# A change to a kernel

A Trainium2 kernel in Tile. Each change is traced through the code before it is run; then its result is given, and at the end why.

## The inputs

From the reference program:

~~~python
D_MODEL = 1024
BATCH = 1
SEQ = 1024
DEPTH = 1
DEC_BATCH = 1
DEC_SEQ = 32
PAST_LEN = 1024
CHUNK = 64
Q_BLOCK = 128
N_HEADS_A = D_MODEL // 256
HEAD_DIM_A = 64
V_DIM_A = 2 * HEAD_DIM_A
QK_WIDTH = N_HEADS_A * 2 * HEAD_DIM_A
WIDTH_A = N_HEADS_A * V_DIM_A
WIDTH_B = D_MODEL - WIDTH_A
A_COLS = 2 * QK_WIDTH + WIDTH_A
IN_COLS = A_COLS + 2 * WIDTH_B
CONV_WIDTH = 31
CONV_PAD = CONV_WIDTH - 1
D_FF = 4 * D_MODEL
N_BUCKETS = 32
MAX_DISTANCE = 128
EPS = 1e-6
NEG_INF = -1e30
kernel_name = 'hymba_diffattn_conformer_stream_step'
_drawn_inputs = setup_inputs
def setup_inputs(seed: int = 0) -> dict:
    key = jax.random.key(seed)
    ks = jax.random.split(key, 24)
    n = jax.random.normal
    f = jnp.float32
    H = N_HEADS_A
    return {
        'x_prompt': n(ks[0], (BATCH, SEQ, D_MODEL), f),
        'x_sample': n(ks[1], (DEC_BATCH, DEC_SEQ, D_MODEL), f),
        'cache_k': n(ks[2], (DEPTH, DEC_BATCH, PAST_LEN, H, 2 * HEAD_DIM_A), f),
        'cache_v': n(ks[3], (DEPTH, DEC_BATCH, PAST_LEN, H, V_DIM_A), f),
        'state_conv': 0.5 * n(ks[4], (DEPTH, DEC_BATCH, CONV_PAD, WIDTH_B), f),
        'rel_bias': 0.5 * n(ks[5], (N_BUCKETS, H), f),
        'ln1_g': 1.0 + 0.05 * n(ks[6], (DEPTH, D_MODEL), f),
        'w_in': n(ks[7], (DEPTH, D_MODEL, IN_COLS), f) * D_MODEL ** -0.5,
        'lambda_q1': 0.1 * n(ks[8], (DEPTH, HEAD_DIM_A), f),
        'lambda_k1': 0.1 * n(ks[9], (DEPTH, HEAD_DIM_A), f),
        'lambda_q2': 0.1 * n(ks[10], (DEPTH, HEAD_DIM_A), f),
        'lambda_k2': 0.1 * n(ks[11], (DEPTH, HEAD_DIM_A), f),
        'subln_g': 1.0 + 0.05 * n(ks[12], (DEPTH, V_DIM_A), f),
        'w_dw': n(ks[13], (DEPTH, CONV_WIDTH, WIDTH_B), f) * CONV_WIDTH ** -0.5,
        'b_dw': 0.02 * n(ks[14], (DEPTH, WIDTH_B), f),
        'conv_ln_g': 1.0 + 0.05 * n(ks[15], (DEPTH, WIDTH_B), f),
        'conv_ln_b': 0.02 * n(ks[16], (DEPTH, WIDTH_B), f),
        'w_out': n(ks[17], (DEPTH, WIDTH_A + WIDTH_B, D_MODEL), f) * (WIDTH_A + WIDTH_B) ** -0.5,
        'ln2_g': 1.0 + 0.05 * n(ks[18], (DEPTH, D_MODEL), f),
        'w_up': n(ks[19], (DEPTH, D_MODEL, D_FF), f) * D_MODEL ** -0.5,
        'w_down': n(ks[20], (DEPTH, D_FF, D_MODEL), f) * D_FF ** -0.5,
        'ln_f_g': 1.0 + 0.05 * n(ks[21], (D_MODEL,), f),
    }
def setup_inputs(seed=0):
    import zlib
    import numpy as np
    out = dict(_drawn_inputs(seed))
    spreads = {}
    factors = {'lambda_k1': 8.0, 'lambda_q2': 8.0, 'b_dw': 4.026, 'conv_ln_b': 7.218}
    for name, (base, spread) in spreads.items():
        noise = np.random.default_rng([zlib.crc32(name.encode()), seed]).standard_normal(out[name].shape)
        drawn = base * np.exp(spread * noise) if base else spread * noise
        out[name] = __import__('jax').numpy.asarray(drawn.astype(out[name].dtype))
    for name, factor in factors.items():
        out[name] = (out[name] * factor).astype(out[name].dtype)
    return out
~~~

## The kernel

This version passes the check below. Parts that the changes do not touch are left out, as marked.

~~~python
from collections import deque
from contextlib import ExitStack
import concourse.bass as bass
import concourse.tile as tile
from concourse import mybir
from concourse._compat import with_exitstack
F32 = mybir.dt.float32
F32R = mybir.dt.float32r
AF = mybir.ActivationFunctionType
ALU = mybir.AluOpType
AX = mybir.AxisListType
P = 128
D = 1024
KC = D // P
NT = 1024
NS = 32
TOK = NT + NS
H = 4
HD = 64
VD = 128
WB = 512
DFF = 4096
CW = 31
PAD = CW - 1
EPS = 1e-6
BIG = 1e30
LAM_INIT = 0.2
HT, GW = TOK // 2, TOK // 4
GRP = ((0, 256), (256, 272), (528, 272), (800, 256))
TT = [(P * j, P) for j in range(8)] + [(NT, NS)]
XSET = ((0, 1), (2, 3, 4), (5, 6), (7, 8))
AGRP = ((0, 384), (384, 384), (768, 288))
ORDER, ATT_RATE = "a0b1cd23", 3
LN_RATE, LN_AT, TAIL_RATE = 2, 69, 1
C_ID, C_SC, C_M, C_CUT, C_J, C_OH, C_SS, C_END = 0, 128, 192, 194, 0, 128, 512, 640
@with_exitstack
def hybrid_step(ctx: ExitStack, tc: tile.TileContext, t):
    nc = tc.nc
    PS = bass.MemoryType.PSUM
    cp = ctx.enter_context(tc.tile_pool(name="cp", bufs=1))
    bigp = ctx.enter_context(tc.tile_pool(name="bigp", bufs=8))
    tTp = ctx.enter_context(tc.tile_pool(name="tTp", bufs=2))
    act = [ctx.enter_context(tc.tile_pool(name=f"act{i}", bufs=4)) for i in range(2)]
    pps = ExitStack()
    psS = pps.enter_context(tc.tile_pool(name="psS", bufs=2, space=PS))
    psM = pps.enter_context(tc.tile_pool(name="psM", bufs=2, space=PS))
    psT = pps.enter_context(tc.tile_pool(name="psT", bufs=2, space=PS))
    dram = ctx.enter_context(tc.tile_pool(name="dram", bufs=1, space=bass.MemoryType.DRAM))
    dma = nc.sync.dma_start
# ... lines 50 to 52 left out
    def split(pool, raw, kc, n, eng=None):
        hi = pool.tile([P, kc, n], F32R, tag="whi", name="whi")
        nc.scalar.activation(hi[:], raw, AF.Copy)
        lo = pool.tile([P, kc, n], F32R, tag="wlo", name="wlo")
        (eng or nc.vector).tensor_tensor(lo[:], raw, hi[:].bitcast(F32), ALU.subtract)
        return hi, lo
    def load_block(w, c0, ks=range(KC), eng=None, early=False):
        r = {}
        rp, rt = (tTp, "tT") if early else (rawp, "raw")
        for q in range(0, len(ks), 4):
            kk = ks[q : q + 4]
            n = len(kk)
            raw = rp.tile([P, 4, P], F32, tag=rt, name="raw")
            dma(raw[:, :n], w[P * kk[0] : P * kk[0] + P * n, c0 : c0 + P].rearrange("(c p) n -> p c n", p=P))
            hi, lo = split(wp, raw[:, :n], n, P, eng)
            for c, k in enumerate(kk):
                r[k] = (hi[:, c, :], lo[:, c, :])
        return r
    def products(out, w, ks, cols, xh, xl, k_outer=False):
        seq = [(a, b, k) for a, b in ((0, xh), (0, xl), (1, xh)) for k in ks]
        if k_outer:
            seq.sort(key=lambda e: ks.index(e[2]))
        for i, (a, b, k) in enumerate(seq):
            nc.tensor.matmul(out, w[k][a][:, cols], b[k], start=i == 0, stop=i == len(seq) - 1)
    bg = deque()
    def tick(n):
        for _ in range(n):
            if bg:
                bg.popleft()()
    cst = cp.tile([P, C_CUT], F32, tag="cst", name="cst")
    mhalf = cp.tile([P, 4], F32, tag="mhalf", name="mhalf")
    ones = cp.tile([P, 1], F32, tag="ones", name="ones")
# ... lines 85 to 87 left out
    def act_tiles(nm):
        return [
            [[act[th].tile([P, 4, HT], F32R, tag="q", name=f"{nm}{p}{kh}{th}") for th in range(2)] for kh in range(2)]
            for p in "hl"
        ]
    def act_groups(hi, lo):
        return [
            [[a[k // 4][c0 // HT][:, k % 4, c0 % HT : c0 % HT + n] for k in range(KC)] for a in (hi, lo)]
            for c0, n in GRP
        ]
    def act_cols(a, k, c0, n):
        r = []
        for th in range(2):
            b0, b1 = max(c0, HT * th), min(c0 + n, HT * th + HT)
            if b0 < b1:
                r.append((a[k // 4][th][:, k % 4, b0 - HT * th : b1 - HT * th], b0 - c0, b1 - b0))
        return r
    x2 = [None] * KC
    ph1 = ExitStack()
    accp = ph1.enter_context(tc.tile_pool(name="accp", bufs=1))
    up_ = ph1.enter_context(tc.tile_pool(name="up", bufs=2))
    w4 = ph1.enter_context(tc.tile_pool(name="w4", bufs=5))
    w2 = ph1.enter_context(tc.tile_pool(name="w2", bufs=4))
    vp = ph1.enter_context(tc.tile_pool(name="vp", bufs=2))
    ldp = ph1.enter_context(tc.tile_pool(name="ldp", bufs=2))
    stp = ph1.enter_context(tc.tile_pool(name="stp", bufs=2))
    d0p = ph1.enter_context(tc.tile_pool(name="d0p", bufs=1))
    rawp = ph1.enter_context(tc.tile_pool(name="rawp", bufs=2))
    wp = ph1.enter_context(tc.tile_pool(name="wp", bufs=4))
    sm = ph1.enter_context(tc.tile_pool(name="sm", bufs=4))
    def small_params():
        cs2 = tTp.tile([P, C_END], F32, tag="tT", name="cs2")
        dma(cs2[:], t["cst2"])
        rows = tTp.tile([P, 640], F32, tag="tT", name="rows")
# ... lines 122 to 127 left out
        st = ldp.tile([P, WB], F32, tag="ld", name="st")
        dma(st[0:PAD, :], t["state_conv"][0, 0])
        ps = psT.tile([P, 512], F32, tag="tp", name="pprm")
# ... lines 131 to 134 left out
        pcol = cp.tile([P, 21], F32, tag="pcol", name="pcol")
# ... lines 136 to 138 left out
        wdw = cp.tile([P, 4, 48], F32, tag="wdw", name="wdw")
# ... lines 140 to 144 left out
        st2 = cp.tile([P, 4, 32], F32, tag="st2", name="st2")
# ... lines 146 to 148 left out
        lq = w2.tile([P, 4, HD], F32, tag="w2", name="lq")
        for i, nm in enumerate(("lambda_q1", "lambda_k1", "lambda_q2", "lambda_k2")):
            dma(lq[:, i, :], t[nm].broadcast_to([P, HD]))
        ld = sm.tile([P, 4], F32, tag="ld", name="ld", bufs=1)
# ... lines 153 to 157 left out
        neglam = cp.tile([P, 2], F32, tag="neglam", name="neglam")
# ... lines 159 to 163 left out
        rb = sm.tile([32, H], F32, tag="rb", name="rb", bufs=1)
        dma(rb[:], t["rel_bias"])
        pb = psT.tile([P, 512], F32, tag="tp", name="pbv")
        nc.tensor.matmul(pb[0:H, 0:384], rb[:], cs2[0:32, C_OH : C_OH + 384], start=True, stop=True)
        bv = w2.tile([H, 384], F32, tag="w2", name="bv")
        nc.vector.tensor_copy(bv[:], pb[0:H, 0:384])
        bvd = dram.tile([H, 384], F32, tag="bvd", name="bvd")
        dma(bvd[:], bv[:])
        hk = w4.tile([P, H, 256], F32, tag="w4", name="hk")
        hs = w2.tile([64, 2, 160], F32, tag="w2", name="hs")
# ... lines 174 to 179 left out
        nbd = dram.tile([H, P, 256], F32, tag="nbd", name="nbd")
        for h2 in range(2):
            pn = psT.tile([P, 512], F32, tag="tp", name="pn")
# ... lines 183 to 186 left out
            nb = w2.tile([P, 2, 256], F32, tag="w2", name="nb")
# ... lines 188 to 190 left out
        pn = psT.tile([P, 512], F32, tag="tp", name="pn2")
# ... lines 192 to 194 left out
        sb = w2.tile([P, 2, 160], F32, tag="w2", name="sb")
        nc.vector.tensor_copy(sb[:].rearrange("p h k -> p (h k)"), pn[:, 0:320])
        sbd = dram.tile([P, 2, 160], F32, tag="sbd", name="sbd")
# ... lines 198 to 202 left out
    def x_load(j):
        c0, n = TT[j]
        xts[j] = w4.tile([P, D], F32, tag="w4", name="xt")
        dma(xts[j][:n], x_p[c0 : c0 + n] if n == P else x_s)
    XT = []
    xTd = dram.tile([P, KC, TOK], F32, tag="xTd", name="xTd")
    rss = {}
    def x_stat(j):
        c0, n = TT[j]
        ss = sm.tile([P, 1], F32, tag="ss", name="ss")
        if j < 2:
            nc.vector.tensor_tensor_reduce(
                ac[:n, j % 4, 0:D], xts[j][:n], xts[j][:n], 1.0, 0.0, ALU.mult, ALU.add, ss[:n]
            )
        else:
            nc.scalar.activation(ac[:n, j % 4, 0:D], xts[j][:n], AF.Square, accum_out=ss[:n])
        rss[j] = sm.tile([P, 1], F32, tag="rs", name="rs")
        nc.vector.tensor_scalar(rss[j][:n], ss[:n], 1.0 / D, EPS, ALU.mult, ALU.add)
        nc.gpsimd.tensor_tensor(rss[j][:n], rss[j][:n], mhalf[:n, 0:1], ALU.pow)
    def x_group(g):
        tiles = XSET[g]
        c0 = TT[tiles[0]][0]
        w = sum(TT[j][1] for j in tiles)
        for k in range(0, KC, 2):
            ps = psS.tile([P, 2, 512], F32, tag="S", name="pst")
# ... lines 228 to 233 left out
            for kk in range(2):
                if g == 0:
                    XT.append(bigp.tile([P, TOK], F32, tag="big", name="xT"))
                nc.scalar.activation(XT[k + kk][:, c0 : c0 + w], ps[:, kk, 0:w], AF.Copy)
        pr = psT.tile([P, 512], F32, tag="tp", name="prx")
# ... lines 239 to 243 left out
        for k in range(KC):
            hf = w2.tile([P, 512], F32, tag="w2", name="hfx")[:, 0:w]
# ... lines 246 to 259 left out
    def dense(w, kind, ix, g, k_outer=False):
        c0, n = GRP[g]
        pt = psM.tile([P, 512], F32, tag="mm", name="pm")
        ps = pt[:, 0:n]
        products(ps, w, range(KC), slice(0, P), *hx[g], k_outer=k_outer)
        if kind == "b":
            if g == 0:
                u2s[ix] = up_.tile([P, 1116], F32, tag="u2", name="u2")
# ... lines 268 to 280 left out
        elif kind == "q":
            if g == 0:
                kq["q", ix] = kq_tiles()
                qbs[ix] = vp.tile([P, 2, NS], F32, tag="qb", name="qb", bufs=3)
# ... lines 285 to 295 left out
        else:
            if g == 0:
                tT[kind, ix] = tTp.tile([P, TOK], F32, tag="tT", name="tT")
            nc.scalar.activation(tT[kind, ix][:, c0 : c0 + n], ps, AF.Copy)
    def natural(src, ps, half):
        for s in range(4):
            c0 = 512 * half + P * s
            nc.tensor.transpose(ps[:, P * s : P * s + P], src[:, c0 : c0 + P], ident)
    def kq_tiles():
        return [bigp.tile([P, TOK], F32R, tag="big", name=nm) for nm in ("kqh", "kql")]
    def kq_split(src):
        hi, lo = kq_tiles()
        nc.scalar.activation(hi[:, 0:NT], src[:, 0:NT], AF.Copy)
        nc.vector.tensor_tensor(lo[:, 0:NT], src[:, 0:NT], hi[:, 0:NT].bitcast(F32), ALU.subtract)
        return hi, lo
    late = deque()
    def k_out(ix, kT, half):
        ps = psM.tile([P, 512], F32, tag="mm", name="pk")
        st = stp.tile([P, 4, P], F32, tag="st", name="stk")
        if half < 2:
            natural(kT, ps, half)
            nc.scalar.activation(st[:].rearrange("p j d -> p (j d)"), ps[:], AF.Copy)
            dma(t["o_k_prompt"][0, 0, 512 * half : 512 * half + 512, ix, :].rearrange("(j p) d -> p j d", p=P), st[:])
        else:
            nc.tensor.transpose(ps[0:NS, 0:P], kT[:, NT:TOK], ident)
            nc.scalar.activation(st[0:NS, 0, :], ps[0:NS, 0:P], AF.Copy)
            dma(t["o_k_sample"][0, 0, :, ix, :], st[0:NS, 0, :])
    def dense_end(kind, ix):
        if kind == "a":
# ... lines 325 to 327 left out
            ps = psM.tile([P, 512], F32, tag="mm", name="pco")
            nc.tensor.transpose(ps[0:PAD, 0:P], u2[:, 1024:1054], ident)
            nc.tensor.transpose(ps[0:PAD, P : 2 * P], u2[:, 1086:1116], ident)
            co = stp.tile([32, 256], F32, tag="st", name="co")
# ... lines 332 to 343 left out
        elif kind == "k":
            kT = tT.pop(("k", ix))
            kq["k", ix] = kq_split(kT)
            kns[ix] = vp.tile([P, NS], F32, tag="kns", name="kns", bufs=3)
            nc.vector.tensor_copy(kns[ix][:], kT[:, NT:TOK])
            late.extend([lambda half=half: k_out(ix, kT, half) for half in range(3)])
        elif kind == "v":
            vT = tT.pop(("v", ix))
            nbs[ix] = vp.tile([P, 256], F32, tag="nb", name="nb")
            dma(nbs[ix][:], nbd[ix])
            Vh[ix] = vp.tile([P, 8, P], F32, tag="V", name="V")
            for half in range(2):
                ps = psM.tile([P, 512], F32, tag="mm", name="pv")
                natural(vT, ps, half)
                nc.scalar.activation(Vh[ix][:, 4 * half : 4 * half + 4, :], ps[:].rearrange("p (j d) -> p j d", j=4), AF.Copy)
            ps = psM.tile([P, 512], F32, tag="mm", name="pv2")
            nc.tensor.transpose(ps[0:NS, 0:P], vT[:, NT:TOK], ident)
            vn[ix] = vp.tile([NS, P], F32, tag="vn", name="vn")
# ... lines 362 to 364 left out
    NY, NE = 543, 558
    d0s = {}
    def conv_step(cb, j):
# ... lines 368 to 374 left out
        elif j == 16:
            d0s[cb] = d0p.tile([P, NE], F32, tag="d0", name="d0")
# ... lines 377 to 390 left out
    def ln_tile(j):
        c0, n = TT[j]
        a0 = c0 if n == P else 1054
        ps = psM.tile([P, 4, P], F32, tag="mm", name="pln")
        for cb in (3, 2, 1, 0):
            nc.tensor.transpose(ps[:n, cb, :], acc[cb][:, a0 : a0 + n], ident)
        yn[j] = ac[:, :, c0 : c0 + P] if n == P else up_.tile([P, 4, P], F32, tag="u2", name="yn")
        y = yn[j]
        nc.scalar.activation(y[:n], ps[:n], AF.Copy)
        st = sm.tile([P, 6], F32, tag="st6", name="st6")
        nc.vector.bn_stats(st[:n], y[:n])
        mv = sm.tile([P, 2], F32, tag="mv", name="mv")
        nc.vector.bn_aggr(mv[:n], st[:n])
        rs = sm.tile([P, 2], F32, tag="rsl", name="rsl")
# ... lines 405 to 408 left out
    def ln_back(g, cb):
        c0, w = AGRP[g]
        ps = psM.tile([P, 512], F32, tag="mm", name="plb")
        for j in range(3 * g, 3 * g + 3):
            t0, n = TT[j]
            nc.tensor.transpose(ps[:, t0 - c0 : t0 - c0 + n], yn[j][:n, cb, :], ident[:n, :n])
        th = stp.tile([P, 384], F32, tag="st", name="thc")
        gs, bs = pcol[:, 4 + cb : 5 + cb], pcol[:, 8 + cb : 9 + cb]
        nc.scalar.activation(th[:, :w], ps[:, :w], AF.Tanh, scale=gs, bias=bs)
        z2 = acc[cb][:, c0 : c0 + w]
        nc.scalar.activation(z2, ps[:, :w], AF.Identity, scale=gs, bias=bs)
        nc.vector.scalar_tensor_tensor(z2, th[:, :w], 1.0, z2, ALU.add, ALU.mult)
    def to_cat(kc, c0, n, src):
        for (hi, o, m), (lo, _, _) in zip(act_cols(cath, kc, c0, n), act_cols(catl, kc, c0, n)):
            nc.scalar.activation(hi, src[:, o : o + m], AF.Copy)
            nc.vector.tensor_tensor(lo, src[:, o : o + m], hi.bitcast(F32), ALU.subtract)
    spilled = {}
    pend = []
    ascr = dram.tile([P, 2, H, TOK], F32, tag="ascr", name="ascr")
    def att_scores(h, i, s0):
# ... lines 429 to 432 left out
        mn = sm.tile([P, 4], F32, tag="mn", name="mn")
        s1 = sm.tile([P, 2], F32, tag="s1", name="s1")
        if i < 4:
            st = psS.tile([P, 2, 512], F32, tag="S", name="ps")
            sc = [st[:, m, 0:nk] for m in range(2)]
        else:
            sc = [psS.tile([P, 1024], F32, tag="S", name="ps")[:, 0:nk] for m in range(2)]
        (kh, kl), (qh, ql) = kq["k", h], kq["q", h]
        for c0 in range(0, nk, 512):
# ... lines 442 to 451 left out
        for m in range(2):
# ... lines 453 to 458 left out
            if i >= 4 or m == 0:
                pt = w4.tile([P, 1024], F32, tag="w4", name="p")
# ... lines 461 to 470 left out
    def att_values(h, i, a, o, ss):
        nb_ = i + 1
        aT = w4.tile([P, 1024], F32, tag="w4", name="aT") if i >= 4 else w2.tile([P, 512], F32, tag="w2", name="aT")
        for j0 in range(0, nb_, 4):
            j1 = min(nb_, j0 + 4)
            ps = psT.tile([P, 512], F32, tag="tp", name="pat")
# ... lines 477 to 479 left out
        po = psT.tile([P, P], F32, tag="tp", name="po")
# ... lines 481 to 484 left out
    def sub_norm(h, g, o, ss, n, nb_, s0, gc):
        rs = sm.tile([P, 3], F32, tag="rsq" if s0 is not None else "rss", name="rsq", bufs=2)
        if s0 is None:
            nc.vector.tensor_scalar(rs[:n, :nb_], ss[:n, :nb_], 1.0 / VD, EPS, ALU.mult, ALU.add)
        else:
            nc.vector.scalar_tensor_tensor(rs[:, :nb_], s0[:, :nb_], EPS, s0[:, :nb_], ALU.mult, ALU.mult)
            nc.vector.scalar_tensor_tensor(rs[:, :nb_], ss[:, :nb_], 1.0 / VD, rs[:, :nb_], ALU.mult, ALU.add)
        nc.gpsimd.tensor_tensor(rs[:n, :nb_], rs[:n, :nb_], mhalf[:n, :nb_], ALU.pow)
        nc.vector.tensor_tensor(
            o[:n, :nb_, :], o[:n, :nb_, :], rs[:n, :nb_].unsqueeze(2).to_broadcast([n, nb_, P]), ALU.mult
        )
        return lambda: sub_norm_out(h, g, o, n, nb_, s0, gc)
    def sub_norm_out(h, g, o, n, nb_, s0, gc):
        ps = psT.tile([P, 512], F32, tag="tp", name="pot")
# ... lines 499 to 504 left out
        for hc, sl, c, m in parts:
            c0, src = AGRP[g][0] + c, ps[:, sl]
            if cath is None:
                his = [(w2.tile([P, 384], F32R, tag="w2", name="ahi")[:, 0:m], 0, m)]
                los = [(w2.tile([P, 384], F32R, tag="w2", name="alo")[:, 0:m], 0, m)]
# ... lines 510 to 533 left out
        for th in range(2):
# ... lines 535 to 543 left out
    def sample_scores(pr, half, hh):
        ck = t["cache_k"][0, 0]
        if half == 0 and hh == 0:
            ssc[pr] = w4.tile([P, TOK], F32, tag="w4", name="psm")
        h = 2 * pr + hh
        kn = ldp.tile([P, 4, P], F32, tag="ld", name="kn")
        dma(kn[:], ck[512 * half : 512 * half + 512, h, :].rearrange("(j p) d -> p j d", p=P))
        pk = psT.tile([P, 512], F32, tag="tp", name="pkc")
        for s in range(4):
            nc.tensor.transpose(pk[:, P * s : P * s + P], kn[:, s, :], ident)
        kc = w2.tile([P, 512], F32, tag="w2", name="kc")
        nc.scalar.activation(kc[:], pk[:], AF.Copy)
        r = slice(64 * hh, 64 * hh + 64)
        ps = psT.tile([P, 512], F32, tag="tp", name="pss")
# ... lines 558 to 560 left out
    def sample_softmax(pr):
        p = ssc.pop(pr)
        pn = psT.tile([P, 512], F32, tag="tp", name="psn")
# ... lines 564 to 567 left out
        sb = ldp.tile([P, 160], F32, tag="ld", name="sb")
        dma(sb[:], sbd[:, pr, :])
        mn = sm.tile([P, 1], F32, tag="mns", name="mns", bufs=1)
# ... lines 571 to 573 left out
        s = sm.tile([P, 4], F32, tag="ssm", name="ssm", bufs=1)
        nc.scalar.activation(p[:], p[:], AF.Exp, bias=mn[:, 0:1], scale=-1.0, accum_out=s[:, 0:1])
        nc.vector.reciprocal(s[:, 3:4], s[:, 0:1])
        misc = w2.tile([P, 384], F32, tag="w2", name="misc")
# ... lines 578 to 580 left out
    def sample_combine(pr):
        p, misc, cf = sat[pr]
        pt = psT.tile([P, 512], F32, tag="tp", name="pst2")
        for j in range(8):
            nc.tensor.matmul(pt[:, 64 * j : 64 * j + 64], p[:, P * j : P * j + P], cf, start=True, stop=True)
        aT = w2.tile([P, 512], F32, tag="w2", name="aTs")
        nc.scalar.activation(aT[:], pt[:], AF.Copy)
        sat[pr] = aT, misc
        pt2 = psT.tile([P, 512], F32, tag="tp", name="pst3")
        nc.tensor.matmul(pt2[0:NS, 0:64], p[:, 1024:TOK], cf, start=True, stop=True)
        nc.scalar.activation(misc[0:NS, 64:128], pt2[0:NS, 0:64], AF.Copy)
    sss = {}
    def sample_values(pr, hh):
# ... lines 594 to 597 left out
        if hh == 0:
            sss[pr] = sm.tile([P, 3], F32, tag="sss", name="sss", bufs=1)
        ss = sss[pr]
        h = 2 * pr + hh
        po = psT.tile([P, P], F32, tag="tp", name="pso")
        for half in range(2):
            vc = ldp.tile([P, 4, P], F32, tag="ld", name="vc")
# ... lines 605 to 618 left out
    def resid(ob):
        if ob in (4, 5):
            x2[ob] = tTp.tile([P, TOK], F32, tag="tT", name="x2")
        else:
            x2[ob] = bigp.tile([P, TOK], F32, tag="big", name="x2")
        dma(x2[ob][:], xTd[:, ob, :])
# ... lines 625 to 627 left out
    def scores(h, i):
        g = i // 3
        if i % 3 == 0:
            s0s[h, g] = sm.tile([P, 3], F32, tag="s0", name="s0")
        cur[h, i] = att_scores(h, i, s0s[h, g][:, i % 3 : i % 3 + 1])
    def unit(h, i):
# ... lines 634 to 638 left out
        if i % 3 == 0:
            os_[h, g] = (
                w2.tile([P, 3, P], F32, tag="w2", name="o"), sm.tile([P, 3], F32, tag="ssq", name="ssq")
# ... lines 642 to 647 left out
    def flush():
        while pend:
            pend.pop(0)()
    def att_tick(n):
        for _ in range(n):
            if att:
                att.popleft()()
            if smp:
                smp.popleft()()
# ... lines 657 to 663 left out
    ac = accp.tile([P, 4, 1088], F32, tag="acc", name="ac")
# ... lines 665 to 667 left out
    g1r = stp.tile([KC, P], F32, tag="st", name="g1r")
# ... lines 669 to 671 left out
    pg = psT.tile([P, 512], F32, tag="tp", name="pg")
    nc.tensor.transpose(pg[:, 0:KC], g1r[:], ident[0:KC, 0:KC])
    g1c = cp.tile([P, KC], F32, tag="g1c", name="g1c")
# ... lines 675 to 678 left out
    ws.append(load_block(w_in, blocks[1][0], eng=nc.gpsimd, early=True))
# ... lines 680 to 722 left out
    for th in range(2):
        for cb in range(4):
            bg.append(lambda cb=cb, th=th: to_cat(4 + cb, HT * th, HT, acc[cb][:, HT * th : HT * th + HT]))
    def out_part(ob, w, ks, gs=range(4), k_outer=True):
        for g in gs:
            c0, n = GRP[g]
            pt = psM.tile([P, 512], F32, tag="mm", name="pm")
            products(pt[:, 0:n], w, ks, slice(0, P), *cx[g], k_outer=k_outer)
            xs = x2[ob][:, c0 : c0 + n]
            nc.vector.tensor_tensor(xs, pt[:, 0:n], xs, ALU.add)
# ... lines 733 to 737 left out
    PARTS = [0, 1], [4, 5, 6, 7], [2, 3]
    def part(i, ob):
        out_part(ob, load_block(w_out, P * ob, PARTS[i], eng=nc.gpsimd), PARTS[i])
    for o2 in range(0, 6, 2):
        w = {}
        for ob in (o2, o2 + 1):
            resid(ob)
            w[ob] = load_block(w_out, P * ob, PARTS[0], eng=nc.gpsimd)
        for gs in ((0, 1), (2, 3)):
            for ob in (o2, o2 + 1):
                out_part(ob, w[ob], PARTS[0], gs)
    tick(len(bg))
    while att or smp:
        att_tick(1)
    flush()
    for ob in range(6):
# ... lines 754 to 756 left out
    for ob in range(3):
        part(2, ob)
    ph1.close()
    sm2 = ctx.enter_context(tc.tile_pool(name="sm2", bufs=2, side="right"))
    ph2 = ExitStack()
    wq = ctx.enter_context(tc.tile_pool(name="wq", bufs=14, reuse_waits="tile"))
    q2 = ctx.enter_context(tc.tile_pool(name="q2", bufs=8, reuse_waits="tile"))
    sqp = ph2.enter_context(tc.tile_pool(name="sqp", bufs=2, reuse_waits="tile"))
    ssacc = bigp.tile([P, TOK], F32, tag="big", name="ssacc")
    def quad(pool, nm, dt=F32):
        return pool.tile([P, 4, HT], dt, tag="q", name=nm)
    def split_to(raw, hi, lo):
        nc.scalar.activation(hi, raw, AF.Copy)
        nc.vector.tensor_tensor(lo, raw, hi.bitcast(F32), ALU.subtract)
        return hi, lo
    def w_tile(nm, dt=F32R):
        return wq.tile([P, 4, P], dt, tag="w", name=nm)
    def w_raw(w, r0, c0, n=4):
        raw = w_tile("wraw", F32)[:, 0:n, :]
        dma(raw, w[r0 : r0 + P * n, c0 : c0 + P].rearrange("(c p) n -> p c n", p=P))
        return raw
    def w_split(raw):
        if raw.shape[1] == 2:
            both = w_tile("wboth")
            return split_to(raw, both[:, 0:2, :], both[:, 2:4, :])
        return split_to(raw, w_tile("whi")[:], w_tile("wlo")[:])
    B = [[quad(q2, f"B{kh}{th}") for th in range(2)] for kh in range(2)]
    Bs = [[quad(q2, f"B{kh}0{p}", F32R) for p in "hl"] for kh in range(2)]
    def rows_in(ob, c0, n):
        xs = x2[ob][:, c0 : c0 + n]
        if ob == 0:
            nc.scalar.activation(ssacc[:, c0 : c0 + n], xs, AF.Square)
        else:
            sq = sqp.tile([P, 272], F32, tag="sq", name="sq2")[:, 0:n]
            nc.scalar.activation(sq, xs, AF.Square)
            nc.gpsimd.tensor_tensor(ssacc[:, c0 : c0 + n], ssacc[:, c0 : c0 + n], sq, ALU.add)
        kh, k, th, s = ob // 4, ob % 4, c0 // HT, slice(c0 % HT, c0 % HT + n)
        nc.scalar.activation(B[kh][th][:, k, s], xs, AF.Copy, scale=pcol[:, 12 + ob : 13 + ob])
        if th == 0:
            split_to(B[kh][0][:, k, s], Bs[kh][0][:, k, s], Bs[kh][1][:, k, s])
    T = {}
    def b_sums(g):
        s = slice(GW * g, GW * g + GW)
        sub = lambda o, a, b: nc.vector.tensor_tensor(o[:, :, s], a, b, ALU.subtract)
        if g == 0:
            for i in (1, 2, 4):
                T[i] = quad(act[0], f"T{i}")
        sub(T[1], B[0][1][:, :, s], B[0][0][:, :, s])
        sub(T[2], B[1][1][:, :, s], T[1][:, :, s])
        sub(B[0][1], B[1][1][:, :, s], B[0][1][:, :, s])
        sub(T[4], B[1][0][:, :, s], T[2][:, :, s])
    wo = {}
    for ob in range(3, KC):
# ... lines 810 to 817 left out
    x2d = dram.tile([P, KC, TOK], F32, tag="x2d", name="x2d")
    def spill(th):
        for ob in (0, 1, 2, 3, 6, 7, 4, 5):
            dma(x2d[:, ob, HT * th : HT * th + HT], x2[ob][:, HT * th : HT * th + HT])
    ups_a = {}
    def up_a(p):
        ups_a[p] = [w_split(w_raw(w_up, 512 * kh, 256 * p)) for kh in range(2)]
    for c0, n in GRP:
        for ob in range(3):
            rows_in(ob, c0, n)
    for g in range(4):
        for ob in range(3, KC):
            ps = psM.tile([P, 512], F32, tag="mm", name="pw")
            c0, w = GRP[g]
            v = ps[:, 0:w]
            products(v, wo[ob], PARTS[2] if ob < 6 else [4, 5, 6, 7, 0, 1, 2, 3], slice(0, P), *cx[g])
            xs = x2[ob][:, c0 : c0 + w]
            nc.vector.tensor_tensor(xs, v, xs, ALU.add)
            rows_in(ob, c0, w)
        if g == 1:
            spill(0)
        if g == 2:
            up_a(0)
            b_sums(0)
    pps.close()
    psF = ctx.enter_context(tc.tile_pool(name="psF", bufs=4, space=PS, reuse_waits="tile"))
    NP_, NPRE = DFF // 256, 5
    ud = dram.tile([7, NP_, P, HT], F32, tag="ud", name="ud")
    def acc_tile():
        return psF.tile([P, 2, 512], F32, tag="f", name="pf")
    def mm1(out, w, b, c0, n, first):
        seq = [(w[i], b[j], k) for i, j in ((0, 0), (0, 1), (1, 0)) for k in range(4)]
        for i, (wi, bj, k) in enumerate(seq):
            nc.tensor.matmul(
                out, wi[:, k, :], bj[:, k, c0 : c0 + n],
                start=first and i == 0, stop=i == len(seq) - 1, skip_group_check=not first,
            )
    def mm(ps, w, b, first):
        for hb in range(2):
            mm1(ps[:, hb, 0:GW], w, b, GW * hb, GW, first)
        return ps[:, :, 0:GW]
    def halves(x):
        return x.rearrange("p (b n) -> p b n", b=2)
    def relu2(dst, src):
        nc.scalar.activation(dst, src, AF.Relu)
        nc.scalar.activation(dst, dst, AF.Square)
    praw = {}
    def up_load(p, pool):
        praw[p] = pool.tile([P, 4, HT], F32, tag="q", name="praw").rearrange("p k n -> p (k n)")[:, 0:2048].rearrange(
            "p (k n) -> p k n", k=8
        )
        dma(praw[p], w_up[:, 256 * p : 256 * p + 256].rearrange("(k p) n -> p k n", p=P))
# ... lines 870 to 874 left out
        def part(i):
            if i == 6:
                s3.append(w_tile("s3", F32)[:])
                tt(s3[0], a11, a21, ALU.subtract)
                tt(s1, a21, a22, ALU.add)
                tt(a11, s1, a11, ALU.subtract)
            if i == 3:
                tt(a12, a12, a11, ALU.subtract)
            return {1: a11, 6: a11, 2: a12, 7: s3 and s3[0], 5: s1, 4: a22, 3: a12}[i]
        return part
    def up_s(p, first):
        part = up_parts(p)
        r = {i: w_split(part(i)) for i in ((1, 6, 2, 7, 5, 3, 4) if first else (6, 7, 5, 3, 4))}
        if first:
            ups_a[p] = [r[1], r[2]]
        return [r[i] for i in (6, 7, 5, 3, 4)]
    BX = {n: tuple(x[:] for x in Bs[n - 1]) for n in (1, 2)}
    slot0 = {}
    def store(p, j, t, n=2):
        dma(ud[j : j + n, p].rearrange("j p n -> p j n"), t[:, 0:n, :])
    def up_p1(p):
        ps = acc_tile()
        v = mm(ps, ups_a[p][0], BX[1], True)
        t = slot0[p] = bigp.tile([P, 2, HT], F32, tag="big", name="o0")
        nc.scalar.activation(halves(t[:, 1, :]), v, AF.Copy)
        return ps
    def up_p2(p, ps, u11=None):
        u11 = halves(slot0[p][:, 0, :] if u11 is None else u11)
        nc.scalar.activation(u11, mm(ps, ups_a.pop(p)[1], BX[2], False), AF.Relu)
        nc.scalar.activation(u11, u11, AF.Square)
    def up_steps(p, ws, ps1):
        t0 = slot0.pop(p)
        u11, p1 = t0[:, 0, :], t0[:, 1, :]
        t1 = bigp.tile([P, 2, HT], F32, tag="big", name="o1")
        c12, c22 = t1[:, 0, :], t1[:, 1, :]
        t2 = bigp.tile([P, 2, HT], F32, tag="big", name="o2")
        c21 = t2[:, 0, :]
        add = lambda o, ps, b: nc.vector.tensor_tensor(halves(o), ps, halves(b), ALU.add)
        sub = lambda o, a, b: nc.vector.tensor_tensor(o, a, b, ALU.subtract)
        add(c12, mm(acc_tile(), ws[0], BX[6], True), p1)
        yield
        if ps1 is not None:
            up_p2(p, ps1, u11)
            yield
        pc = acc_tile()
        add(c22, mm(pc, ws[1], BX[7], True), c12)
        yield
        pd = acc_tile()
        add(c22, mm(pd, ws[2], BX[5], True), c22)
        relu2(c22, c22)
        yield
        pre = t2[:, 1, :]
        add(pre, mm(pd, ws[3], BX[3], False), c12)
        relu2(pre, pre)
        t3 = o3q[:, 2 * (p % 2), :] if p >= NP_ - 2 else tTp.tile([P, HT], F32, tag="tT", name="o3")[:]
        sub(p1, pre, u11)
        sub(t3, c22, p1)
        store(p, 0, t0)
        dma(ud[6, p], t3)
        yield
        add(c21, mm(pc, ws[4], BX[4], False), c12)
        sub(c12, c22, pre)
        store(p, 2, t1)
        relu2(c21, c21)
        sub(pre, c21, t3)
        store(p, 4, t2)
    rsd = dram.tile([1, TOK], F32, tag="rsd", name="rsd")
    def row_stat():
        v = bigp.tile([P, 2, HT], F32, tag="big", name="vrow")
        for th in range(2):
            ps = acc_tile()
            for hb in range(2):
                c0 = HT * th + GW * hb
                nc.tensor.matmul(ps[0:1, hb, 0:GW], ones[:], ssacc[:, c0 : c0 + GW], start=True, stop=True)
            nc.vector.tensor_scalar(halves(v[0:1, th, :]), ps[0:1, :, 0:GW], 1.0 / D, EPS, ALU.mult, ALU.add)
        dma(rsd[:], v[0:1].rearrange("p b n -> p (b n)"))
    def to_x(n):
        raw, ph, pl = {
            6: (T[2], act[1], act[1]), 7: (B[0][1], act[1], act[1]), 5: (T[1], act[0], q2), 4: (T[4], q2, act[0]),
            3: (B[1][1], act[0], q2),
        }[n]
        BX[n] = split_to(raw[:], quad(ph, f"X{n}h", F32R)[:], quad(pl, f"X{n}l", F32R)[:])
    pend1 = None
    for p in range(NPRE):
        ps = up_p1(p)
        if pend1:
            up_p2(*pend1)
        pend1 = p, ps
        if p == 0:
            b_sums(1)
            spill(1)
            to_x(6)
            to_x(7)
        if p + 1 < NPRE:
            up_a(p + 1)
        if p == 1:
            to_x(5)
        if p == 2:
            to_x(4)
            to_x(3)
    up_load(0, q2)
    up_load(1, act[0])
    nxt = up_s(0, False)
    up_p2(*pend1)
    row_stat()
    for p in range(NP_ - 2):
        ws = nxt
        ps1 = up_p1(p) if p >= NPRE else None
        up_load(p + 2, (q2, act[0])[p % 2])
        if p + 1 < NP_ - 2:
# ... lines 985 to 987 left out
    UVAR = {1: 0, 2: 4, 6: 6, 7: 2, 4: 5, 5: 1, 3: 3}
    ops_u, raw_u = {}, {}
    def u_load(c, i, pool=act[0]):
        raw_u[c, i] = quad(pool, "du")[:]
        dma(raw_u[c, i], ud[UVAR[i], 4 * c : 4 * c + 4].rearrange("k p n -> p k n"))
    def u_split(c, i):
        ops_u[c, i] = split_to(raw_u.pop((c, i)), quad(q2, "dh", F32R)[:], quad(q2, "dl", F32R)[:])
    last = [NP_ - 2, NP_ - 1]
    o3q = quad(q2, "o3q")
    u_load(0, 1, q2)
    u_split(0, 1)
    u_load(0, 2, q2)
    by = {}
    raws = [up_parts(p) for p in last]
# ... lines 1002 to 1006 left out
    steps = [up_steps(p, [by[p, i] for i in (6, 7, 5, 3, 4)], ps1) for p, ps1 in [(p, up_p1(p)) for p in last]]
    while steps:
        steps = [s for s in steps if next(s, steps) is not steps]
    ph2.close()
    phd = ExitStack()
    lnp = phd.enter_context(tc.tile_pool(name="lnp", bufs=1, reuse_waits="tile"))
    wd = w_down.rearrange("(a s p) n -> s p a n", s=2, p=P)
    NCH = NP_ // 4
    xa = [bigp.tile([P, 2, HT], F32, tag="big", name="xa") for _ in range(KC)]
    a2t = [tTp.tile([P, 2, HT], F32, tag="tT", name="a2") for _ in range(2)]
    a2 = [a2t[m // 2][:, m % 2, :] for m in range(4)]
    ACC = {2: a2}
    for nm, kh, th in ((1, 0, 0), (5, 0, 1), (3, 1, 0), (4, 1, 1)):
        ACC[nm] = [xa[4 * kh + m][:, th, :] for m in range(4)]
    FT = [(P * j, P) for j in range(4)] + [(4 * P, HT - 4 * P)]
    FT += [(HT, 91), (HT + 91, 91), (HT + 182, 90), (HT + 272, P), (HT + 400, P)]
    rs2 = sm2.tile([P, len(FT)], F32, tag="rs2", name="rs2", bufs=1)
    vb = lnp.tile([P, TOK], F32, tag="vb", name="vb")
    def row_scales():
        dma(vb[:], rsd[:].broadcast_to([P, TOK]))
        nc.gpsimd.memset(rs2[:], 1.0)
        for j, (c0, n) in enumerate(FT):
            dma(rs2[0:n, j : j + 1], rsd[:, c0 : c0 + n].rearrange("o n -> n o"))
        nc.vector.reciprocal(rs2[:], rs2[:])
    xq = {}
    def residual_load(kh, th):
        xq[kh, th] = quad(act[0], "xq")
        dma(xq[kh, th][:], x2d[:, 4 * kh : 4 * kh + 4, HT * th : HT * th + HT])
    def residual(kh, th):
        x = xq.pop((kh, th))
        v = vb[:, HT * th : HT * th + HT].unsqueeze(1).to_broadcast([P, 4, HT])
        nc.vector.tensor_tensor(x[:], x[:], v, ALU.mult)
        for m in range(4):
            a = xa[4 * kh + m][:, th, :]
            nc.vector.tensor_tensor(a, a, x[:, m, :], ALU.add)
    raws, sums = {}, {}
    def d_a(c, i):
        s, dh = ((0, 0), (1, 0), (0, 1), (1, 1))[i]
        raws[c, i] = quad(act[1], "da")[:, :, 0:512]
        dma(raws[c, i], wd[s][:, 4 * c : 4 * c + 4, 512 * dh : 512 * dh + 512])
    PRODS = (1, 2, 6, 7, 4, 5, 3)
    def w_of(c, i):
        if i in (1, 2):
            return raws[c, i - 1]
        if i == 6:
            a11, a12, a21, a22 = [raws[c, j] for j in range(4)]
            s1 = sums[c, 5] = quad(act[0], "ds1")[:, :, 0:512]
            nc.vector.tensor_tensor(s1, a21, a22, ALU.add)
            nc.vector.tensor_tensor(a11, s1, a11, ALU.subtract)
            nc.vector.tensor_tensor(a21, a22, a11, ALU.subtract)
            nc.vector.tensor_tensor(a12, a12, a11, ALU.subtract)
            sums[c, 6], sums[c, 7], sums[c, 3], sums[c, 4] = a11, a21, a12, a22
        return sums[c, i]
    def w_prep(c, i):
        raw = w_of(c, i)
        return [w_split(raw[:, :, P * m : P * m + P]) for m in range(4)]
    def add(o, ps):
        nc.vector.tensor_tensor(o, ps, o, ALU.add)
    fin = deque()
    def fin_step():
        if fin:
            fin.popleft()()
    began = set()
    held = {}
    last5 = []
    LAST = ((0, 272, (5, 6, 7)), (272, 256, (8, 9)))
    def d_run(c, i, w):
        end = c == NCH - 1
        u = ops_u.pop((c, i))
        if end and i == 5:
            last5[:] = w, u
            return
        if end and i == 3:
            for c0, n, tiles in LAST:
                for a, wu in ((4, last5), (5, (w, u))):
                    for m in range(4):
                        if a == 4 and m % 2 == 0:
                            held[m] = held[m + 1] = acc_tile()
                        ps = held[m][:, m % 2, 0:n]
                        mm1(ps, wu[0][m], wu[1], c0, n, a == 4)
                        add(ACC[a][m][:, c0 : c0 + n], ps)
                        fin_step()
                fin.extend([lambda j=j: final(j) for j in tiles])
            return
        second = i in (2, 4, 3)
        for m in range(4):
            ps = held.pop(m) if second else acc_tile()
            if i in (1, 7, 5):
                held[m] = ps
            v = mm(ps, w[m], u, not second)
            a = {1: 2, 2: 1, 6: 2, 7: 4, 4: 3, 5: 4, 3: 5}[i]
            if (a, m) in began:
                add(halves(ACC[a][m]), v)
            else:
                began.add((a, m))
                nc.scalar.activation(halves(ACC[a][m]), v, AF.Copy)
            if end and i in (6, 7, 4):
                o = ACC[{6: 3, 7: 4, 4: 5}[i]][m]
                nc.vector.tensor_tensor(o, o, a2[m], ALU.add)
        if end and i == 4:
            fin.extend([lambda j=j: final(j) for j in range(5)])
    def final(j):
        c0, n = FT[j]
        th = c0 // HT
        ps = psF.tile([P, KC, P], F32, tag="f", name="pfin")
        for k in (4, 5, 6, 7, 0, 1, 2, 3):
            nc.tensor.transpose(ps[:n, k, :], xa[k][:, th, c0 - HT * th : c0 - HT * th + n], ident)
        y = quad(act[j % 2], "y").rearrange("p k n -> p (k n)")[:n, 0:D]
        f = ps[:n].rearrange("p k d -> p (k d)")
        ss = sm2.tile([P, 1], F32, tag="ssf", name="ssf", bufs=5)[:n]
        r = rs2[:n, j : j + 1]
        nc.scalar.activation(y, f, AF.Square, scale=r, accum_out=ss)
        nc.vector.tensor_scalar(ss, ss, 1.0 / D, EPS, ALU.mult, ALU.add)
        nc.gpsimd.tensor_tensor(ss, ss, mhalf[:n, 0:1], ALU.pow)
        nc.vector.tensor_tensor(ss, ss, r, ALU.mult)
        nc.vector.scalar_tensor_tensor(y, f, ss, lnfb[:n], ALU.mult, ALU.mult)
# ... lines 1123 to 1127 left out
    seq = [(c, i) for c in range(NCH) for i in PRODS]
    loads = deque()
    for c in range(NCH):
        loads.extend([
# ... lines 1132 to 1134 left out
    def load_step():
        if loads:
            for k, c, i in loads.popleft():
                (d_a if k == "a" else u_load)(c, i)
    RES = {(1, 2): (0, 0), (1, 4): (1, 0), (2, 2): (0, 1), (2, 4): (1, 1)}
# ... lines 1140 to 1142 left out
    for n, (c, i) in enumerate(seq):
        w = nw
        load_step()
        if n + 1 < len(seq):
            u_split(*seq[n + 1])
            nw = w_prep(*seq[n + 1])
        if (c, i) == (0, 3):
            row_scales()
        if (c, i) in RES:
            residual_load(*RES[c, i])
        if (c, i) == (NCH - 1, 4):
            lnfb = quad(act[1], "lnfb").rearrange("p k n -> p (k n)")[:, 0:D]
            dma(lnfb, t["ln_f_g"].unsqueeze(0).broadcast_to([P, D]))
        d_run(c, i, w)
        if (c, i) in RES:
            residual(*RES[c, i])
    while fin:
        fin_step()
    phd.close()
_INS = ["x_prompt", "x_sample", "cache_k", "cache_v", "state_conv", "rel_bias", "ln1_g", "w_in",
        "lambda_q1", "lambda_k1", "lambda_q2", "lambda_k2", "subln_g", "w_dw", "b_dw", "conv_ln_g",
        "conv_ln_b", "w_out", "ln2_g", "w_up", "w_down", "ln_f_g"]
_OUTS = [
# ... lines 1166 to 1169 left out
def _bucket(rel):
    n = abs(rel)
    if n < 8:
        b = n
    else:
        b = 8 + sum(n >= s for s in (12, 16, 23, 32, 46, 64, 91))
    return b + (16 if rel > 0 else 0)
# ... lines 1177 to 1193 left out
def kernel(**inputs):
# ... lines 1195 to 1201 left out
    for name in _INS:
        a = _np.ascontiguousarray(inputs[name])
        arrays[f"in_{name}"] = a
        t[name] = nc.dram_tensor(f"in_{name}", a.shape, _mybir.dt.from_np(a.dtype), kind="ExternalInput").ap()
    for name, a in _constants().items():
        arrays[f"in_{name}"] = a
        t[name] = nc.dram_tensor(f"in_{name}", a.shape, F32, kind="ExternalInput").ap()
    for name, shape in _OUTS:
        t[name] = nc.dram_tensor(name, shape, F32, kind="ExternalOutput").ap()
# ... lines 1211 to 1215 left out
~~~

## The check

Each version is built for the chip and then run in the instruction-level simulator with its race detector on. The run must end, and the outputs must be finite and agree with the reference within bounds. A version can fail by a data race, a semaphore race, a deadlock, NaN or inf, wrong values, a read of memory that it has not written, or a refusal by the build. The simulator fills memory that was never written with NaN and refuses most reads of bytes that still belong to an earlier tile. Tile gives a tile its slot at its first write; tiles of one tag take their slots in the order in which the code first writes them, while other ready work may be reordered; a deadlock over slots is found when the kernel is built.

## Change 1, to the kernel above

~~~diff
--- before.py
+++ after.py
@@ -795,16 +795,19 @@
         if th == 0:
             split_to(B[kh][0][:, k, s], Bs[kh][0][:, k, s], Bs[kh][1][:, k, s])
     T = {}
-    def b_sums(g):
-        s = slice(GW * g, GW * g + GW)
-        sub = lambda o, a, b: nc.vector.tensor_tensor(o[:, :, s], a, b, ALU.subtract)
-        if g == 0:
+    def b_sums(g, which, k0, n):
+        if not T:
             for i in (1, 2, 4):
                 T[i] = quad(act[0], f"T{i}")
-        sub(T[1], B[0][1][:, :, s], B[0][0][:, :, s])
-        sub(T[2], B[1][1][:, :, s], T[1][:, :, s])
-        sub(B[0][1], B[1][1][:, :, s], B[0][1][:, :, s])
-        sub(T[4], B[1][0][:, :, s], T[2][:, :, s])
+        s = slice(GRP[g][0] - HT, GRP[g][0] - HT + GRP[g][1])
+        k = slice(k0, k0 + n)
+        sub = lambda o, a, b: nc.vector.tensor_tensor(o[:, k, s], a[:, k, s], b[:, k, s], ALU.subtract)
+        if 1 in which:
+            sub(T[1], B[0][1], B[0][0])
+        if 2 in which:
+            sub(T[2], B[1][1], T[1])
+            sub(B[0][1], B[1][1], B[0][1])
+            sub(T[4], B[1][0], T[2])
     wo = {}
     for ob in range(3, KC):
         if ob < 6:
@@ -825,6 +828,7 @@
     for c0, n in GRP:
         for ob in range(3):
             rows_in(ob, c0, n)
+    SUMS = {3: [((1,), 0, 4)], 5: [((2,), 0, 2)], 6: [((2,), 2, 1)], 7: [((2,), 3, 1)]}
     for g in range(4):
         for ob in range(3, KC):
             ps = psM.tile([P, 512], F32, tag="mm", name="pw")
@@ -834,11 +838,13 @@
             xs = x2[ob][:, c0 : c0 + w]
             nc.vector.tensor_tensor(xs, v, xs, ALU.add)
             rows_in(ob, c0, w)
+            if g > 1 and ob in SUMS:
+                for a in SUMS[ob]:
+                    b_sums(g, *a)
         if g == 1:
             spill(0)
         if g == 2:
             up_a(0)
-            b_sums(0)
     pps.close()
     psF = ctx.enter_context(tc.tile_pool(name="psF", bufs=4, space=PS, reuse_waits="tile"))
     NP_, NPRE = DFF // 256, 5
@@ -950,8 +956,8 @@
         dma(rsd[:], v[0:1].rearrange("p b n -> p (b n)"))
     def to_x(n):
         raw, ph, pl = {
-            6: (T[2], act[1], act[1]), 7: (B[0][1], act[1], act[1]), 5: (T[1], act[0], q2), 4: (T[4], q2, act[0]),
-            3: (B[1][1], act[0], q2),
+            6: (T[2], act[1], act[1]), 7: (B[0][1], act[1], act[1]), 5: (T[1], act[0], q2), 4: (T[4], q2, q2),
+            3: (B[1][1], q2, q2),
         }[n]
         BX[n] = split_to(raw[:], quad(ph, f"X{n}h", F32R)[:], quad(pl, f"X{n}l", F32R)[:])
     pend1 = None
@@ -961,7 +967,6 @@
             up_p2(*pend1)
         pend1 = p, ps
         if p == 0:
-            b_sums(1)
             spill(1)
             to_x(6)
             to_x(7)
@@ -969,18 +974,18 @@
             up_a(p + 1)
         if p == 1:
             to_x(5)
-        if p == 2:
-            to_x(4)
-            to_x(3)
-    up_load(0, q2)
-    up_load(1, act[0])
+            for pp, pool in ((0, q2), (2, q2), (1, act[0])):
+                up_load(pp, pool)
+    to_x(3)
+    to_x(4)
     nxt = up_s(0, False)
     up_p2(*pend1)
     row_stat()
     for p in range(NP_ - 2):
         ws = nxt
         ps1 = up_p1(p) if p >= NPRE else None
-        up_load(p + 2, (q2, act[0])[p % 2])
+        if p:
+            up_load(p + 2, (q2, act[0])[p % 2])
         if p + 1 < NP_ - 2:
             nxt = up_s(p + 1, p + 1 >= NPRE)
         for _ in up_steps(p, ws, ps1):
~~~

### Trace

1. Hunks in order.
   - `b_sums(g, which, k0, n)`: columns now come from `GRP`, the k range is sliced, and the three `T` tiles (pool `act[0]`, tag "q") are created on the first call.
   - `SUMS`: `b_sums` is called per block `ob` for g = 2 and 3.
   - `b_sums(0)` after g == 2 is removed.
   - `to_x`: product 4 moves from `q2, act[0]` to `q2, q2`; product 3 moves from `act[0], q2` to `q2, q2`.
   - `b_sums(1)` at p == 0 is removed.
   - At p == 1, `up_load` runs for (0, q2), (2, q2), (1, act[0]); `to_x(3)` and `to_x(4)` move after the `NPRE` loop.
   - The main loop skips its load at p == 0.

2. Columns of the new sums. For g = 2, `GRP[2]` is (528, 272), so `s` is 0..272; for g = 3 it is (800, 256), so `s` is 272..528. Together they cover `HT` = 528 with no gap. `rows_in` writes `B[kh][1]` at `c0 % HT`, which gives 0 for 528 and 272 for 800, so the columns match. The `B[kh][0]` tiles were written whole in groups 0 and 1. Coverage is complete.

3. Are the k rows present when summed? At ob 3, `((1,), 0, 4)` reads `B[0][1]` and `B[0][0]`, k 0..3. Blocks 0, 1, 2 were written for every group by the `for ob in range(3): rows_in` loop, and block 3 has just been written. At ob 5, k 0..1 of `B[1][1]` are blocks 4 and 5; at ob 6, k 2 is block 6; at ob 7, k 3 is block 7. No row is read before its write.

4. Could the in-place update destroy an operand? `sub(B[0][1], B[1][1], B[0][1])` comes after `T[1]` has read the old `B[0][1]` at ob 3 of the same group. `T[2]` reads `T[1]`, and `T[4]` reads `T[2]`, in the old order. Operands are all SBUF fp32 on VectorE with equal shapes such as [128, 1, 272]. Tile records these dependencies, so nothing is left unordered.

5. Slots for `T`. The `act[0]` pool has 4 slots. `act_tiles` puts four tiles (h and l, two kh) for th = 0 there. Columns below 528 are groups 0 and 1, so their last matmul reads in this loop are at g == 1. The first `b_sums` is at g == 2, so three slots become free without a circular wait. `act[1]` is filled by the th = 1 tiles until g == 3, then by X6h, X6l, X7h, X7l: exactly 4. These fit.

6. Slots of `q2`, before the change. `q2 = ... bufs=8`, one tag "q" through `quad`. It begins with `B` (4 tiles) and `Bs` (4 tiles), 8 in all. `BX = {n: tuple(x[:] for x in Bs[n - 1]) ...}` keeps the four `Bs` tiles as operands of `up_p1` and `up_p2` through the last pair, p = 14 and 15. The old code added X5l, X4h, X3l and one praw: 4 + 3 + 1 = 8. In `act[0]` there were X5h, X4l, X3h and one praw: 4. Both were exactly full.

7. Slots of `q2`, after the change. Long-lived: four `Bs`, X5l, X3h, X3l, X4h, X4l. That is 9 tiles against 8 slots, before any praw is counted. The diff touches neither `bufs=8` nor the use of `Bs`. Do any of the nine die early? X3, X4 and X5 are read by `up_steps` for every p: `mm(pd, ws[2], BX[5], True)`, `mm(pd, ws[3], BX[3], False)`, `mm(pc, ws[4], BX[4], False)`. So each stays live through the up projection, and first needs to exist for p = 0.

8. First writes in tag order. After the four `B` and four `Bs`: X5l takes the slot of a finished `B` (`B[0][0]`, `B[1][0]` after the sums and the splits, `B[0][1]` after `to_x(7)`). praw0 and praw2 take the other two. `B[1][1]` is still held, because `to_x(3)` reads it. The eight slots are now four `Bs`, X5l, praw0, praw2, `B[1][1]`. X3h, the next first write, has no slot until praw0 is released.

9. Can later work free praw0? `up_s(0, False)` follows in code but needs no X, so its subtractions and splits may be scheduled ahead, subject to its `wq` slots. Suppose it completes: X3h gets praw0's slot. X3l, the next in the tag, then needs praw2 or `B[1][1]`. `B[1][1]` is read by the split that writes X3l itself (`raw - hi`), so it cannot go first. That leaves praw2, whose reader is `up_s(2)`.

10. Can `up_s(2)` run before X3 exists? Its splits take `wq` tiles, 14 slots, in code order behind those of p = 0 and p = 1. Each `up_s(p, False)` makes five hi/lo pairs, 10 tiles. The pairs for products 3 and 4 of p = 0 and p = 1 cannot be released without `BX[3]` and `BX[4]`, so 8 tiles stay held. Products 6, 7, 5 of p = 2 could come through the remaining 6, but its product-3 and product-4 parts need further tiles; even the most generous case, in which praw2 is freed, only gives X3l a slot.

11. Generous case continued. Suppose praw0 and praw2 are both gone and `B[1][1]` is gone after X3l. Slots: four `Bs`, X5l, X3h, X3l, and one free, taken by X4h. X4l then waits for one of those eight. X4h is read by the split that writes X4l, and later by product 4. X5l and X3 are read by all remaining `up_steps`.

12. Could a `Bs` tile be freed instead? That needs `up_p1` and `up_p2` of p = 5..15, whose `psF` tiles (4 slots, tag "f") are first written after those of p = 0. In p = 0, `pc = acc_tile()` is held until `mm(pc, ws[4], BX[4], False)`, and so is `pc` of each later p, besides the `wq` pair of product 4. Those fill long before p = 15. So the `Bs` tiles wait for X4l, and X4l waits for them. This is a cycle over slots, independent of timing.

13. Left-out lines: part of `up_parts` is not printed; it cannot reduce the nine tiles. `act[0]` has idle slots, but the pools do not lend slots to one another.

14. Weighing. The new sums cover every row and column, and no race or unwritten read appears. The `q2` tag needs nine simultaneously live tiles in eight slots, so a first write waits for a release that itself waits on it. That holds on every schedule, and slot cycles are found when the kernel is built. The forecast is a deadlock.

Verdict before the run: it deadlocks (chance of passing: 3 in 100).

### Result

The version deadlocked.

~~~text
DeadlockException: Deadlock detected!
Tile da_10425 (needed by I-10426, InstDMACopy from kernel.py::1051) is waiting for a slot of tag 'q' of pool 'act1' (bufs=4); all of that tag's slots are held by X6h_6663, X6l_6664, X7h_6667, X7l_6668.
Tile X3l_6942 (needed by I-6944, InstTensorTensor from kernel.py::770) is waiting for a slot of tag 'q' of pool 'q2' (bufs=8); all of that tag's slots are held by B00h_6077, B00l_6078, B10h_6079, B10l_6080, B11_6076, X3h_6941, X5l_6749, praw_6754.
Tile praw_7903 (needed by I-7904, InstDMACopy from kernel.py::875) is waiting for a slot of tag 'q' of pool 'act0' (bufs=4); all of that tag's slots are held by T4_6407, X5h_6748, praw_7180, praw_7524.
Tile pf_7261 (needed by I-7262, InstMatmult from kernel.py::857) is waiting for a slot of tag 'f' of pool 'psF' (bufs=4); all of that tag's slots are held by pf_7063, pf_7089, pf_7209, pf_7235.
Tile wlo_7191 (needed by I-7193, InstTensorTensor from kernel.py::770) is waiting for a slot of tag 'w' of pool 'wq' (bufs=14); all of that tag's slots are held by s3_7182, whi_6966, whi_6970, whi_7022, whi_7027, whi_7031, whi_7186, whi_7190, wlo_6967, wlo_6971, wlo_7023, wlo_7028, wlo_7032, wlo_7187.
If the tiles on a line above must be live at the same time, raise bufs= for their tag or give some of them another tag.
  line 1216, in kernel: with _tile.TileContext(nc, schedule_with_timeline_sim=True) as tc:
~~~

## Trying a fix

Step 7 already found it: "X3l_6942" lacks a ninth "q2" slot beside four Bs tiles, "X5l_6749", "X3h_6941", "B11_6076" and "praw_6754", likely block 2. Long-lived tiles must return to seven, and block 2's load must follow both conversions, with 4 before 3.

~~~diff
--- before.py
+++ after.py
@@ -957,6 +957,6 @@
     def to_x(n):
         raw, ph, pl = {
-            6: (T[2], act[1], act[1]), 7: (B[0][1], act[1], act[1]), 5: (T[1], act[0], q2), 4: (T[4], q2, q2),
-            3: (B[1][1], q2, q2),
+            6: (T[2], act[1], act[1]), 7: (B[0][1], act[1], act[1]), 5: (T[1], act[0], q2), 4: (T[4], q2, act[0]),
+            3: (B[1][1], act[0], q2),
         }[n]
         BX[n] = split_to(raw[:], quad(ph, f"X{n}h", F32R)[:], quad(pl, f"X{n}l", F32R)[:])
@@ -975,8 +975,8 @@
         if p == 1:
             to_x(5)
-            for pp, pool in ((0, q2), (2, q2), (1, act[0])):
+            for pp, pool in ((0, q2), (1, act[0])):
                 up_load(pp, pool)
+    to_x(4)
     to_x(3)
-    to_x(4)
     nxt = up_s(0, False)
     up_p2(*pend1)
@@ -985,6 +985,5 @@
         ws = nxt
         ps1 = up_p1(p) if p >= NPRE else None
-        if p:
-            up_load(p + 2, (q2, act[0])[p % 2])
+        up_load(p + 2, (q2, act[0])[p % 2])
         if p + 1 < NP_ - 2:
             nxt = up_s(p + 1, p + 1 >= NPRE)
~~~

Seven lasting tiles plus one raw block fill q2; three plus one fill act[0]. X4h and X4l take the spare slots, X3h takes T4's, and X3l takes praw0's once up_s(0) ends; B11 then admits block 2. The risk is that up_s(0) must finish before X3l. It needs no X3 or X4, and the failed run evidently released praw0 first, so a pass is likely. Chance of passing: 86 in 100.

The patched version passed the check.

The pass confirms that the first writes now find slots, which includes the reading, partly over left-out `up_parts` lines, that `up_s(0)` frees `praw0` first; no chip ran it. It cures the fault, giving up block 2's early load and both `q2` placements. "must follow both conversions, with 4 before 3" is too strong about the order: with 3 before 4, X4l would wait for `praw1`, and `up_s(1)` freeing it might also serve. No hunk was tested alone.

## Why change 1 failed

A tag serves first writes in code order, as the check's text says, and a tile keeps its slot until its last use. A split's input is still in use when its second output is first written, so it cannot supply that slot.

Before the change, each of `q2` and `act[0]` kept room for one `praw` beside its lasting tiles. `to_x(4)` and `to_x(3)` preceded every `up_load`, so no raw block stood ahead of X3 or X4.

On a chip. The build stops while the instructions are being ordered, so no program exists and nothing reaches a chip.

The trace in hindsight. Steps 7 to 9 decided it, and they hold: nine tiles for eight slots, and X3l stuck after X3h.

Step 10 is false in "the remaining 6"; its 8 tiles do stay held, but two more do too. The listed `wq` holders include ten tiles from p = 0 and 1 (by id order also the product-5 pair of p = 1), leaving four for `up_s(2)`, one of them its `s3`, which the step omitted. So products 6, 7 and 5 do not all come through. That closes the cycle: X3l waits for "praw_6754", whose reader `up_s(2)` is stopped at "wlo_7191", and `wq` is held in part by pairs that need `BX[3]` and `BX[4]`.

Step 13 is false in "`act[0]` has idle slots": T4, X5h and two `praw` held all four at the stop. The patched version still puts X4l and X3h there, because it keeps one `praw` at a time beside X5h, X4l and X3h.

Step 11's generous case was never reached; X4h did not get its turn.

To carry over. When a change moves long-lived tiles between pools or loads earlier, recount for each tag every tile still read later against `bufs`. Then check that the tile whose release the next first write needs does not itself wait on that write.
